# A change to a kernel

A Trainium2 kernel in raw Bass. Each change is traced through the code before it is run; then its result is given, and at the end why.

## The inputs

From the reference program:

~~~python
D_MODEL = 1024
BATCH = 1
SEQ = 512
DEPTH = 1
HEAD_DIM = 64
DSA_HEADS = 8
DIFF_HEADS = 4
DIFF_DIM = 64
IDX_HEADS = 8
IDX_DIM = 64
TOPK_MAX = 256
D_FF = 4 * D_MODEL
ROPE_THETA = 10000.0
EPS = 1e-6
Q_BLOCK = 128
NEG = -1e30
DSA_W = DSA_HEADS * HEAD_DIM
DIFF_W = DIFF_HEADS * 2 * DIFF_DIM
MIX_W = DSA_W + DIFF_W
IN_SIZES = (DSA_W, DSA_W, DSA_W,
            IDX_HEADS * IDX_DIM, IDX_DIM, IDX_HEADS,
            DIFF_W, DIFF_W, DIFF_W)
IN_COLS = int(sum(IN_SIZES))
SPLIT_POINTS = tuple(int(v) for v in np.cumsum(IN_SIZES)[:-1])
f32 = jnp.float32
N_HEADS_ATTN = 8
N_KV_HEADS = 2
HEAD_DIM_ATTN = 64
ATTN_GROUP = N_HEADS_ATTN // N_KV_HEADS
WINDOW = 128
ATTN_BLOCK = WINDOW
N_REL_BUCKETS = 32
REL_MAX_DISTANCE = 128
N_HEADS_MLSTM = 4
HEAD_DIM_MLSTM = 128
MLSTM_CHUNK = 64
CONV_WIDTH = 5
ATTN_Q_W = N_HEADS_ATTN * HEAD_DIM_ATTN
ATTN_KV_W = N_KV_HEADS * HEAD_DIM_ATTN
MLSTM_W = N_HEADS_MLSTM * HEAD_DIM_MLSTM
MLSTM_GATE_W = 2 * 2 * N_HEADS_MLSTM
def setup_inputs(seed=0):
    out = dict(first_inputs(seed))
    for name, value in second_inputs(seed + 1).items():
        if name != "x":
            out[name + "_2"] = value
    return out
def setup_inputs(seed=0):
    import zlib
    import numpy as np
    out = dict(_drawn_inputs(seed))
    spreads = {}
    factors = {'g_post_mix': 2.721,
     'g_pre_mlp': 2.857,
     'g_post_mlp': 2.903,
     'lambda_q1': 8.0,
     'norm1_g_2': 8.0,
     'attn_q_gain_2': 8.0,
     'attn_k_gain_2': 8.0,
     'attn_sink_2': 8.0,
     'rel_bias_table_2': 2.926,
     'mlstm_conv_b_2': 64.0,
     'mlstm_out_gain_2': 8.0,
     'merge_b_2': 8.0,
     'norm2_g_2': 4.714,
     'b_router_group_2': 5.27,
     'b_router_expert_2': 7.163}
    for name, (base, spread) in spreads.items():
        noise = np.random.default_rng([zlib.crc32(name.encode()), seed]).standard_normal(out[name].shape)
        drawn = base * np.exp(spread * noise) if base else spread * noise
        out[name] = __import__('jax').numpy.asarray(drawn.astype(out[name].dtype))
    for name, factor in factors.items():
        out[name] = (out[name] * factor).astype(out[name].dtype)
    return out
~~~

## The kernel

This version passes the check below. Parts that the changes do not touch are left out, as marked.

~~~python
import math
from contextlib import ExitStack
import numpy as np
import concourse.bass as bass
from concourse import mybir
F32 = mybir.dt.float32
I32 = mybir.dt.int32
ALU = mybir.AluOpType
ACT = mybir.ActivationFunctionType
AX = mybir.AxisListType
P = 128
D = 1024
SEQ = 512
NT = SEQ // P
KT = D // P
# ... lines 16 to 28 left out
NE, NG, EPG = 32, 4, 8
BLK = 96
NBLK = -(-SEQ // BLK)
N_SMALL = 15
MAXJOBS = 2 * SEQ // BLK
# ... lines 34 to 37 left out
def build(nc, io, out):
    ctx = ExitStack()
    with ctx:
        def sb(name, shape, dt=F32):
            return ctx.enter_context(nc.sbuf_tensor(name, shape, dt))
        def sem(name):
            return ctx.enter_context(nc.semaphore(name))
        ps = ctx.enter_context(nc.psum_tensor("ps", [P, 8, 512], F32))
# ... lines 46 to 54 left out
        stage = sb("stage", [P, 2, D])
        smb = sb("smb", [P, 4, 512])
        ptb = sb("ptb", [P, 2, 512])
        gb = sb("gb", [P, D])
        ident = sb("ident", [P, P])
# ... lines 60 to 71 left out
        ss, std, rstd = col(16), col(16), col(16)
# ... lines 73 to 104 left out
        gw = [gb[:, a:b] for a, b in ((0, 64), (64, 352), (352, 448), (448, 736))]
# ... lines 106 to 119 left out
        N_VECS = 3 * KT + 4 + 1 + 8 + 16 + 8 * CONV
# ... lines 121 to 125 left out
        sink = sb("sink", [P, 8])
        gqk = sb("gqk", [P, 2])
# ... lines 128 to 134 stand in the diff
        br = sb("br", [P, NG + NE])
        lg = cbuf[:, 0:NT * (NG + NE)].rearrange("p (i c) -> p i c", i=NT)
# ... lines 137 to 142 left out
        idsT = cbuf[0:BLK, 1024:1024 + BLOCKS].bitcast(I32)
        idcol = sb("idcol", [BLK, 3], I32)
        jobs = sb("jobs", [1, MAXJOBS], I32)
# ... lines 146 to 170 left out
        place_hot = cbuf[:, 1280:1280 + 2 * NT * BLK].rearrange("p (n r) -> p n r", n=2 * NT)
        block_tok, from_block = (cbuf[:, a:a + 2 * NT * BLOCKS].rearrange("p (n b) -> p n b", n=2 * NT)
                                 for a in (1280 + 2 * NT * P, 1280 + 2 * NT * (P + BLOCKS)))
        j_le = smb[0:1, 2, 0:MAXJOBS * NE].rearrange("p (j e) -> p j e", e=NE)
# ... lines 175 to 182 stand in the diff
        l_dram = nc.dram_tensor("bias_scratch", (8, P, 512), F32, kind="Internal").ap()
        w1, w2 = io["w_in"][0], io["w_in_2"][0]
# ... lines 185 to 189 left out
        chunks += [cols_of(io["w_out"][0], 512 * h, 512) for h in range(2)]
# ... lines 191 to 199 left out
        def gates_view(c):
            return ring[c % 2][:, KT * 256:KT * 272].rearrange("p (k n) -> p k n", k=KT)
# ... lines 202 to 213 left out
        turn_src, turn_done, turn_evac = sem("turn_src"), sem("turn_done"), sem("turn_evac")
# ... lines 215 to 237 left out
            sem("em_ready"))
        mb_done, nmd_done, wexp_done, qk_done, sw_done, num_done, hsum_done = (
# ... lines 240 to 246 stand in the diff
            sem("sel_ready"), sem("rank_done"), sem("slots_ready"), sem("y_zero"))
        wr_load, masks_ready = sem("wr_load"), sem("masks_ready")
        fetches = sem("fetches")
        idT_done, ids_ready, job_ready = sem("idT_done"), sem("ids_ready"), sem("job_ready")
        wg_load = [sem(f"wg_load{s}") for s in range(2)]
        wu_load = [sem(f"wu_load{s}") for s in range(2)]
# ... lines 253 to 263 stand in the diff
        G1 += [("ki", 1, 0, kiT), ("wi", 1, 0, None)]
        N_IDX_FROM = len(G1)
        for chunk, dst in ((2, qdT), (3, kdT)):
            G1 += [("rope", chunk, c, dst[:, c, :]) for c in range(4)]
        G1 += [("val", 4, i, vd[:, i, :]) for i in range(NT)]
        for chunk, dst in ((5, qaT), (6, kaT)):
            G1 += [("rope", chunk, c, dst[:, c, :]) for c in range(4)]
# ... lines 271 to 279 left out
        def idx_part(g):
            n = 3 * (g - N_IDX_FROM)
            return list(enumerate(IDX))[n:n + 3] if n >= 0 else []
        IDX_END = N_IDX_FROM + len(IDX) // 3
        units = []
        for i in range(NT):
# ... lines 286 to 288 left out
            for h in range(4):
                maps = [(qdT[64 * c:64 * c + 64, h, i * P:(i + 1) * P], kdT[64 * c:64 * c + 64, h, 0:w], cm)
                        for c in range(2)]
                diffs.append(dict(maps=maps, w=w, k0=0, v=vd, vc=(h * P, (h + 1) * P), oc=(h * P, (h + 1) * P),
                                  kind="diff", tile=i, h=h, g=2 * i, dc=16 * i + 2 * h, last=h == 3, scale=HD ** -0.5))
            for h in range(8):
                r = 64 * (h % 2)
                m = cm if i == 0 else dmask[:, i - 1, 0:w]
                topks.append(dict(maps=[(qaT[r:r + 64, h // 2, i * P:(i + 1) * P], kaT[r:r + 64, h // 2, 0:w], m)],
                                  w=w, k0=0, v=va, vc=(h * HD, (h + 1) * HD), oc=(h * HD, (h + 1) * HD), g=2 * i + 1,
                                  kind="topk", tile=i, h=h, dc=16 * i + 8 + h, last=h == 7, scale=HD ** -0.5))
# ... lines 300 to 303 left out
        for n in range(NT):
            lo, hi = max(0, n - 1), min(NT, n + 2)
            for h in range(8):
# ... lines 307 to 309 left out
                units.append(dict(maps=[(qT[r:r + 64, h // 2, n * P:(n + 1) * P], kdup[r:r + 64, kv, lo * P:hi * P],
                                         bias[:, h, off:off + w])],
                                  w=w, k0=lo, v=va2, vc=(kv * HD, (kv + 1) * HD), oc=(h * HD, (h + 1) * HD),
                                  kind="window", tile=n, h=h, g=2 * NT + n, dc=16 * NT + 8 * n + h, last=h == 7,
# ... lines 314 to 329 left out
        for half in range(2):
# ... lines 331 to 344 left out
        def _(sp):
            for i in range(NT):
                sp.dma_start(x[:, i, :], io["x"][0, i * P:(i + 1) * P, :]).then_inc(x_load[i], 16)
            def load(c, src):
                if c >= 2:
                    sp.wait_ge(*chunk_done[c - 2])
                k, n = src.shape[1], src.shape[2]
                sp.dma_start(ring_view(c, k, n), src).then_inc(ring_load[c % 2], 16)
# ... lines 353 to 355 left out
            for name, pattern in VECS:
                src = io[name][0].rearrange(pattern, p=P)
                sp.dma_start(vec_rows[row:row + src.shape[0], :], src).then_inc(gain_load, 16)
# ... lines 359 to 365 left out
            def small_in(dst, src):
                smalls.append(dst)
                sp.dma_start(dst, src, allow_slow_non_contiguous=True).then_inc(small_load, 16)
            for n, name in enumerate(("lambda_q1", "lambda_k1", "lambda_q2", "lambda_k2")):
                small_in(lam_in[:, n, :], bcast(io[name][0]))
            small_in(rope[:, 0, :], io["rope_cos"])
            small_in(rope[:, 1, :], io["rope_sin"])
            small_in(gateb[:, :], bcast(io["mlstm_gate_b_2"][0].rearrange("a b c -> (a b c)")))
            small_in(sink[:, :], bcast(io["attn_sink_2"][0]))
            for h in range(2):
                small_in(gqk[64 * h:64 * h + 64, 0:1], io["attn_q_gain_2"][0].rearrange("(p o) -> p o", o=1))
                small_in(gqk[64 * h:64 * h + 64, 1:2], io["attn_k_gain_2"][0].rearrange("(p o) -> p o", o=1))
            small_in(btab[:, :], io["rel_bias_table_2"])
            small_in(br[:, 0:NG], bcast(io["b_router_group_2"][0]))
            small_in(br[:, NG:NG + NE], bcast(io["b_router_expert_2"][0]))
# ... lines 381 to 385 left out
            with sp.Fori(0, 3) as it:
                for s in range(2):
                    sp.wait_ge(up_done, it * 8 + 4 * (s + 1))
                    sp.dma_start(ring_view(s, KT, 512), up_cols(bass.ds(it * 1024 + (2 + s) * 512, 512))
                                 ).then_inc(ring_load[s], 16)
            for n in range(8):
                half, q = n // 4, n % 4
                load(C_DOWN + n, io["w_down"][0][q * 1024:(q + 1) * 1024, half * 512:(half + 1) * 512]
                     .rearrange("(k p) c -> p k c", p=P))
            for n, src in enumerate(chunks2):
                load(C_P2 + n, src)
                if C_P2 + n == C_GATES:
                    sp.dma_start(gates_view(C_GATES), cols_of(w2, GM, 16)).then_inc(gates_load, 16)
            for half in range(2):
# ... lines 400 to 403 left out
                sp.wait_ge(*chunk_done[c - 2])
                for j, (name, sm) in enumerate((("w_branch_attn_2", ring_load[c % 2]), ("w_branch_mlstm_2", branch_load))):
                    sp.dma_start(ring[c % 2][:, j * 2048:(j + 1) * 2048].rearrange("p (k n) -> p k n", k=4),
                                 io[name][0][:, half * 512:(half + 1) * 512].rearrange("(k p) c -> p k c", p=P)
                                 ).then_inc(sm, 16)
            for half in range(2):
# ... lines 410 to 416 stand in the diff
                sp.dma_start(views[0][j], source[j][0]).then_inc(loads[j][0], 16)
            slot_free = {c % 2: chunk_done[c] for c in (C_WO2, C_WO2 + 1)}
            first = C_WO2 % 2
            for j in (2, first, 1 - first):
                sp.wait_ge(*(slot_free[j] if j < 2 else (u_done, 8)))
                if j == 1 - first:
                    sp.wait_ge(turn_evac, 48)
                sp.dma_start(views[1][j], source[j][1]).then_inc(loads[j][1], 16)
# ... lines 425 to 442 stand in the diff
            sp.wait_ge(out_store, 16 * NT)
        @block.gpsimd
        def _(pool):
# ... lines 446 to 450 left out
            for t, v in ((ident, 0.0), (cmask, 0.0), (fmask, 0.0), (ones, 0.0)):
                then(pool.memset(t[:, :], v))
            then(pool.affine_select(out=ident[:, :], in_=ident[:, :], compare_op=ALU.not_equal, fill=1.0,
# ... lines 454 to 466 left out
            pool.dma_start(gb[:, :], io["g_post_mix"].partition_broadcast(P).rearrange("p o d -> p (o d)")).then_inc(gb_load, 16)
            pool.wait_ge(x_ready, 4)
            pool.dma_start(y_dram[NE * BLK:ROWS, :].rearrange("(s j) (q c) -> s (j q) c", s=BLK, c=256),
                           cmask[0:BLK, 0:256].unsqueeze(1).broadcast_to([BLK, 4 * MAXJOBS, 256])).then_inc(y_zero, 16)
            pool.dma_start(gb[:, :], io["g_post_mlp"].partition_broadcast(P).rearrange("p o d -> p (o d)")).then_inc(gb_load, 16)
# ... lines 472 to 482 left out
            skew = bass.AP(tensor=l_dram.tensor, offset=P - 1, ap=[[511, P], [P * 512, 8], [1, 3 * P]])
            pool.dma_start(bias, skew).then_inc(bias_load, 16)
# ... lines 485 to 491 stand in the diff
            then(pool.memset(ltri, 0.0))
            pool.affine_select(out=ltri, in_=ltri, compare_op=ALU.is_ge, fill=1.0,
# ... lines 494 to 498 left out
            def fetch(e, s):
                pool.tensor_copy(idcol[:, s:s + 1], idsT[:, bass.ds(e, 1)]).then_inc(idcol_ready, 1)
                pool.wait_ge(idcol_ready, e + 1)
                pool.sem_inc(fetches, 1)
                pool.indirect_dma_start(out=xs[0:BLK, s, :], out_offset=None, in_=h_dram,
                                        in_offset=bass.IndirectOffsetOnAxis(ap=idcol[:, s:s + 1], axis=0)).then_inc(gather[s], 16)
            for e in range(2):
# ... lines 506 to 514 stand in the diff
                    pool.tensor_copy(idcol[:, 2:3], idsT[:, bass.ds(j + NE, 1)]).then_inc(ov["id"], 1)
                    pool.wait_ge(ov["id"], j + 1)
                    pool.sem_inc(fetches, 1)
                    pool.indirect_dma_start(out=xs[0:BLK, 0, :], out_offset=None, in_=h_dram,
                                            in_offset=bass.IndirectOffsetOnAxis(ap=idcol[:, 2:3], axis=0)).then_inc(ov["gather"], 16)
                    pool.wait_ge(ov["store"], j * 16 + 16)
            for s in range(2):
                pool.wait_ge(y_store[s], 16 * (NE // 2))
            for c in range(2):
                for i in range(NT):
                    pool.indirect_dma_start(out=yg[c][:, i, :], out_offset=None, in_=y_dram,
                                            in_offset=bass.IndirectOffsetOnAxis(ap=ipos[:, c, i:i + 1], axis=0),
                                            bounds_check=ROWS - 1).then_inc(y_gather[c][i], 16)
        @block.tensor
        def _(pe):
# ... lines 530 to 536 left out
            def turn(n, tiles=range(NT)):
                for i in tiles:
                    src = (mix if n in (T_MIX, T_BR) else None)
                    if n in NORM:
                        pe.wait_ge(turn_src, 4 * NORM[n] + i + 1)
# ... lines 542 to 546 left out
                    for half in range(2):
                        b = (2 * i + half) % 4
                        take(b)
                        for k in range(4):
                            f = (4 * half + k) * P
                            t = src[:, i, f:f + P] if src is not None else stage[:, i % 2, f:f + P]
                            ins = pe.transpose(ps[:, b, k * P:(k + 1) * P], t, ident[:, :])
# ... lines 554 to 561 left out
            def group(bank, wait, value):
                take(bank)
                free_when[bank] = (wait, value)
            pe.wait_ge(gain_load, 16 * len(VECS))
            pe.transpose(ps[:, 7, 0:N_VECS], vec_rows, ident[0:N_VECS, 0:N_VECS]).then_inc(vecs_done, 1)
# ... lines 567 to 674 left out
            with pe.Fori(0, 4) as it:
                for s in range(2):
                    pe.wait_ge(ring_load[s], it * 16 + 16 * ((C_UP + s) // 2 + 1))
                    for j in range(4):
                        f = 4 * s + j
                        pe.wait_ge(up_free, it * 8 + (f + 1))
# ... lines 681 to 804 left out
            def merge_gates(half):
                for br_ in range(2):
                    c = C_MERGE + 3 * half + br_
                    use_chunk(c)
                    for j in range(4):
                        gs = 8 * half + 4 * br_ + j
                        group(4 + gs % 4, gate_sig, gs + 1)
                        for k in range(KT):
                            ins = pe.matmul(ps[:, 4 + gs % 4, :], ring_view(c, KT, 512)[:, k, j * P:(j + 1) * P],
                                            hT[:, k, :], start=(k == 0), stop=(k == KT - 1))
                        ins.then_inc(proj_done, 1)
            bo = 0
            for half in range(2):
# ... lines 818 to 824 left out
                for j in range(4):
                    for br_ in range(2):
                        bank = (2 * bo + br_) % 4
                        group(bank, u_done, bo + 1)
# ... lines 829 to 835 left out
            pe.wait_ge(u_done, 8)
# ... lines 837 to 840 left out
            for i in range(NT):
# ... lines 842 to 844 left out
                for k in range(KT):
                    ins = pe.matmul(ps[:, 4, i * (NG + NE):(i + 1) * (NG + NE)], hT[:, k, i * P:(i + 1) * P],
                                    wr[:, k, :], start=(k == 0), stop=(k == KT - 1))
# ... lines 848 to 857 left out
            for n in range(2 * NT):
                ins = pe.matmul(ps[0:BLK, 6, 0:BLOCKS], place_hot[:, n, :], block_tok[:, n, :],
# ... lines 860 to 863 left out
            def turn_tokens(src, ready_sem):
                for k in range(KT):
                    ins = pe.transpose(ps[:, k // 4, (k % 4) * BLK:(k % 4 + 1) * BLK],
# ... lines 867 to 927 stand in the diff
            steps = [0]
            def then(ins):
# ... lines 930 to 932 left out
            def sumsq(i, src, out_col, done, n_done):
                act.activation(ptb[:, :, :], src, ACT.Square, accum_out=out_col).then_inc(done, 1)
                act.wait_ge(done, n_done)
# ... lines 936 to 963 left out
            for g, (kind, _, _, dst) in enumerate(G1):
                bank = 4 + g % 4
                if kind in ("rope", "ki"):
# ... lines 967 to 969 left out
                    for r in range(4 if kind == "rope" else 2):
                        ins = act.activation(ptb[32 * r:32 * r + 32, swaps % 2, :],
                                             ps[32 * (r ^ 1):32 * (r ^ 1) + 32, bank, :], ACT.Copy)
                    ins.then_inc(swap_done, 1)
                    swaps += 1
                    if kind == "ki":
                        act.wait_ge(rope_done, swaps)
                        act.activation(kiT[64:128, :], kiT[0:64, :], ACT.Copy).then_inc(ki_dup, 1)
                elif kind == "val":
                    act.wait_ge(proj_done, g + 1)
                    act.activation(dst, ps[:, bank, :], ACT.Copy).then_inc(val_done, 1)
# ... lines 981 to 987 left out
            def attention(us):
# ... lines 989 to 999 left out
                def take_turned(un):
# ... lines 1001 to 1004 left out
                    act.activation(ptb[:, u % 2, 0:un["w"]], ps[:, 4 + u % 2, 0:un["w"]], ACT.Copy).then_inc(pt_ready, 1)
# ... lines 1006 to 1028 left out
            with act.Fori(0, 4) as it:
                for f in range(8):
                    act.wait_ge(up_done, it * 8 + (f + 1))
                    act.activation(smb[:, f % 4, :], ps[:, 4 + f % 4, :], ACT.Relu).then_inc(up_relu, 1)
            act.wait_ge(up_free, FT + 4)
            act.dma_start(onehot, io["bucket_onehot"]).then_inc(onehot_load, 16)
            act.dma_start(wmask, io["window_mask"]).then_inc(onehot_load, 16)
            y_norm_then(1, T_N1)
            convs = vms = qn = oms = 0
            def silu(c):
                act.wait_ge(conv_done, c + 1)
                act.activation(qkT[:, c, :], qkT[:, c, :], ACT.Silu, bias=convb[:, c:c + 1]).then_inc(qk_ready, 1)
# ... lines 1041 to 1046 left out
            for g, (kind, _, c) in enumerate(G2):
# ... lines 1048 to 1059 left out
                if kind == "conv":
                    act.activation(convin[:, convs, 2:514], src, ACT.Copy).then_inc(conv_in, 1)
# ... lines 1062 to 1070 left out
                elif kind in ("qnorm", "knorm"):
# ... lines 1072 to 1074 left out
                    act.activation(stage[:, 0, (qn % 2) * 512:(qn % 2) * 512 + 512], src, ACT.Square).then_inc(sq_done, 1)
                    if qn >= 2:
                        head_std(qn - 1)
                elif kind == "va2":
                    act.activation(va2[:, :, :].rearrange("p i c -> p (i c)"), src, ACT.Copy).then_inc(va2_done, 1)
                    head_std(5)
                    act.wait_ge(qkn_done, 5)
                    act.activation(kdup[64:128, 0, :], kdup[0:64, 0, :], ACT.Copy).then_inc(kdup_done, 1)
                    act.activation(kdup[0:64, 1, :], kdup[64:128, 1, :], ACT.Copy).then_inc(kdup_done, 1)
# ... lines 1084 to 1105 left out
            for a in range(NT + 1):
                if a < NT:
                    if a >= 2:
                        act.wait_ge(mss_done, a - 1)
                    act.activation(stage[:, a % 2, 0:512], mix[:, a, 512:1024], ACT.Square).then_inc(msq_done, 1)
# ... lines 1111 to 1116 left out
            for half in range(2):
                for br_ in range(2):
                    for j in range(4):
# ... lines 1120 to 1122 left out
                        if half:
                            act.wait_ge(u_done, j + 1)
                        b_ = 8 * br_ + 4 * half + j
                        act.activation(gates[:, br_, j, :], ps[:, bank, :], ACT.Sigmoid, bias=mergeb[:, b_:b_ + 1]
                                       ).then_inc(gate_sig, 1)
            for a in range(NT + 1):
                if a < NT:
                    norm(T_N2, a)
                if a >= 1:
                    i = a - 1
                    act.wait_ge(turn_src, 4 * NORM[T_N2] + i + 1)
                    act.dma_start(h_dram[i * P:(i + 1) * P, :], stage[:, i % 2, :]).then_inc(h_store[i % 2], 16)
            for n in range(2):
                act.wait_ge(r_exp, n + 1)
                if n == 0:
# ... lines 1138 to 1153 stand in the diff
            with act.Fori(1, NE // 2) as it:
                for s in range(2):
                    expert(it * 2 + s, s, it)
            act.wait_ge(job_ready, 1)
            for s in range(2):
                act.wait_ge(y_store[s], 16 * (NE // 2))
# ... lines 1160 to 1172 stand in the diff
        def _(dve):
            steps = [0]
# ... lines 1175 to 1181 left out
            def take_turned(n, i):
                for half in range(2):
# ... lines 1184 to 1187 left out
                    dst = (yT if n == T_BR else hT)[:, 4 * half:4 * half + 4, i * P:(i + 1) * P]
                    if n == T_N2 or (n == T_BR and half == 0):
                        dve.tensor_copy(dst, src).then_inc(turn_evac, 1)
                    elif n == T_BR:
                        then(dve.tensor_tensor(dst, src, bc(gcol[:, 4, 4:8], P), ALU.mult))
                        dve.tensor_tensor(dst, dst, sigT[:, :, i * P:(i + 1) * P], ALU.mult).then_inc(turn_evac, 1)
                    else:
                        gi = {T_PRE: 0, T_MIX: 1, T_MLP: 2, T_N1: 3}[n]
                        dve.tensor_tensor(dst, src, bc(gcol[:, gi, 4 * half:4 * half + 4], P), ALU.mult
                                          ).then_inc(turn_evac, 1)
            def norm_stage(n, i):
                q = 4 * NORM[n] + i
                dve.wait_ge(std_done, q + 1)
                then(dve.reciprocal(rstd[:, q:q + 1], std[:, q:q + 1]))
                if i >= 2:
                    dve.wait_ge(turn_done, 8 * n + 2 * (i - 2) + 2)
# ... lines 1204 to 1211 stand in the diff
            def norm(n):
                for a in range(NT + 1):
# ... lines 1214 to 1217 left out
            def add_normed(e, n, i):
# ... lines 1219 to 1223 left out
                st = stage[:, i % 2, :]
                then(dve.scalar_tensor_tensor(out=st.rearrange("p (a b) -> p a b", a=2), in0=ps[:, 2 * i:2 * i + 2, :],
                                              scalar=rsty[:, q:q + 1], in1=gb[:, :].rearrange("p (a b) -> p a b", a=2),
# ... lines 1227 to 1231 left out
            for dst, at, n in ((gcol[:, 0, :], 0, 8), (gcol[:, 2, :], 8, 8), (gcol[:, 3, :], 16, 8), (gcol[:, 4, 4:8], 24, 4),
                               (gcol[:, 5, 0:1], 28, 1), (convb[:, :], 29, 8), (mergeb[:, :], 37, 16)):
                dve.tensor_copy(dst, ps[:, 7, at:at + n])
# ... lines 1235 to 1259 left out
            for g, (kind, _, _, dst) in enumerate(G1):
# ... lines 1261 to 1372 left out
            with dve.Fori(0, 4) as it:
                for f in range(8):
                    dve.wait_ge(up_relu, it * 8 + (f + 1))
# ... lines 1376 to 1477 left out
            def head_sum(r):
# ... lines 1479 to 1487 left out
                for b_ in range(2):
                    dst = mix[:, 2 * b_:2 * b_ + 2, at]
# ... lines 1490 to 1524 left out
            for half in range(2):
                for j in range(4):
                    bo = 4 * half + j
                    dve.wait_ge(y_done, 16 + bo + 1)
                    dve.wait_ge(gate_sig, 8 * half + 4 + j + 1)
# ... lines 1530 to 1532 left out
                    dve.tensor_tensor(a_, a_, b_, ALU.add).then_inc(u_done, 1)
# ... lines 1534 to 1571 left out
            for c, hot in enumerate((r_h1, r_h2)):
# ... lines 1573 to 1593 left out
            then(dve.tensor_scalar(r_ov, r_ov, float(NE - 1), float(BLK), ALU.add, ALU.mult))
            ranks = ps[:, 5, 0:NT * NE].rearrange("p (i e) -> p i e", i=NT)
            over = msel[:, 2, :, :]
            then(dve.tensor_scalar(over, ranks, float(BLK), None, ALU.is_ge))
# ... lines 1598 to 1612 left out
            then(dve.tensor_scalar(r_blk, r_blk, -1.0, float(-BLK), ALU.add, ALU.mult))
            then(dve.tensor_tensor(r_blk, r_blk, rows8, ALU.add))
            dve.tensor_tensor(place_hot, bc(r_blk, BLK), iot[:, 0:BLK].unsqueeze(1).broadcast_to([P, 2 * NT, BLK]),
                              ALU.is_equal).then_inc(slots_ready, 1)
            dve.wait_ge(idT_done, 1)
            dve.tensor_copy(idsT[:, :], ps[0:BLK, 6, 0:BLOCKS]).then_inc(ids_ready, 1)
# ... lines 1619 to 1621 left out
                                   bc(iot[0:1, 0:MAXJOBS], NE), ALU.is_le))
            then(dve.tensor_reduce(j_ex, j_le, AX.X, ALU.add))
# ... lines 1624 to 1654 stand in the diff
                    if c:
                        dve.wait_ge(add_done, i + 1)
# ... lines 1657 to 1678 left out
def kernel(**inputs):
# ... lines 1680 to 1682 left out
    arrays, io = {}, {}
    given = {name: np.ascontiguousarray(inputs[name]) for name in _INS}
    for name, a in {**given, **shape_constants()}.items():
        arrays[f"in_{name}"] = a
        io[name] = nc.dram_tensor(f"in_{name}", a.shape, mybir.dt.from_np(a.dtype), kind="ExternalInput").ap()
    out = nc.dram_tensor("out_x", (1, SEQ, D), F32, kind="ExternalOutput").ap()
    build(nc, io, out)
    r = _run(nc, [arrays], core_ids=[0])
    return r.results[0]["out_x"]
~~~

## The check

Each version is built for the chip and then run in the instruction-level simulator with its race detector on. The run must end, and the outputs must be finite and agree with the reference within bounds. A version can fail by a data race, a semaphore race, a deadlock, NaN or inf, wrong values, a read of memory that it has not written, or a refusal by the build. The simulator fills memory that was never written with NaN and refuses most reads of bytes that still belong to an earlier tile.

## Change 1, to the kernel above

~~~diff
--- before.py
+++ after.py
@@ -128,7 +128,7 @@
         mergeb = sb("mergeb", [P, 16])
         btab = sb("btab", [NE, 8])
         yTw = yT[:, :, :].rearrange("p a b -> p (a b)")
-        late = 32 * BLK
+        late = 3456
         wr = smb[:, 0, 0:KT * (NG + NE)].rearrange("p (k e) -> p k e", k=KT)
         ltri = yTw[:, late:late + P]
         allone = yTw[:, late + P:late + 2 * P]
@@ -175,8 +175,10 @@
         xs = mix[:, 0:2, :]
         ys = mix[:, 2:4, :]
         xsT = yTw[:, 0:16 * BLK].rearrange("p (s k t) -> p s k t", s=2, k=KT)
-        hTe = yTw[:, 16 * BLK:24 * BLK].rearrange("p (s k t) -> p s k t", s=2, k=4)
-        sg = yTw[:, 24 * BLK:32 * BLK].rearrange("p (s k t) -> p s k t", s=2, k=4)
+        hTa = yTw[:, 1536:1792].rearrange("p (k t) -> p k t", k=4)
+        hTb = yTw[:, 1792:1920].rearrange("p (k t) -> p k t", k=4)
+        sga, sgb = yTw[64:128, 1920:2432], yTw[64:128, 2432:2688]
+        hida, hidb = yTw[64:128, 2688:3200], yTw[64:128, 3200:3456]
         yg = [hT[:, :, :].rearrange("p (a c) t -> p a (c t)", a=4), expert_w[0][0].rearrange("p (a c) -> p a c", a=4)]
         h_dram = nc.dram_tensor("h_scratch", (SEQ, D), F32, kind="Internal").ap()
         y_dram = nc.dram_tensor("y_scratch", (ROWS, D), F32, kind="Internal").ap()
@@ -240,7 +242,7 @@
             sem("mb_done"), sem("nmd_done"), sem("wexp_done"), sem("qk_done"), sem("sw_done"),
             sem("num_done"), sem("hsum_done"))
         msq_done, mss_done, mstd_done, mnorm_done = sem("msq_done"), sem("mss_done"), sem("mstd_done"), sem("mnorm_done")
-        gate_done, gate_sig, u_done = sem("gate_done"), sem("gate_sig"), sem("u_done")
+        gate_sig, u_done = sem("gate_sig"), sem("u_done")
         logits_done, r_exp, r_exp_done = sem("logits_done"), sem("r_exp"), sem("r_exp_done")
         h_store = [sem(f"h_store{s}") for s in range(2)]
         sel_ready, rank_done, slots_ready, y_zero = (
@@ -253,11 +255,11 @@
         wd_load = [sem(f"wd_load{s}") for s in range(2)]
         gather = [sem(f"gather{s}") for s in range(2)]
         y_store = [sem(f"y_store{s}") for s in range(2)]
-        idcol_ready, xt_done, xT_ready, gu_done, silu_done, hte_ready, down_done, ys_ready = (
-            sem("idcol_ready"), sem("xt_done"), sem("xT_ready"), sem("gu_done"), sem("silu_done"),
-            sem("hte_ready"), sem("down_done"), sem("ys_ready"))
-        ov = {n: sem(f"over_{n}") for n in
-              ("wg", "wu", "wd", "id", "gather", "xt", "xT", "gu", "silu", "hte", "down", "ys", "store", "free")}
+        idcol_ready = sem("idcol_ready")
+        EXPERT = ("xt", "xT", "gua", "gub", "silua", "silub", "hida", "hidb", "hta", "htb", "hTa", "hTb",
+                  "downa", "downb", "ysa", "ysb")
+        ex = {n: sem(f"ex_{n}") for n in EXPERT}
+        ov = {n: sem(f"over_{n}") for n in ("wg", "wu", "wd", "id", "gather", "store", "free")}
         y_gather = [[sem(f"y_gather{c}_{i}") for i in range(NT)] for c in range(2)]
         add_done, out_store = sem("add_done"), sem("out_store")
         G1 = [("rope", 0, c, qiT[:, c, :]) for c in range(4)]
@@ -410,7 +412,8 @@
                 load(C_WO2 + half, cols_of(io["w_out_2"][0], 512 * half, 512))
             names = ("w_expert_gate_2", "w_expert_up_2", "w_expert_down_2")
             views = [[expert_w[s][j].rearrange("p (k n) -> p k n", k=k) for j, k in enumerate((8, 8, 4))] for s in range(2)]
-            source = [io[nm_].rearrange("l e (k p) n -> (l e) p k n", p=P) for nm_ in names]
+            source = [io[nm_].rearrange("l e (p k) n -> (l e) p k n", p=P) for nm_ in names[:2]]
+            source += [io[names[2]].rearrange("l e (k p) n -> (l e) p k n", p=P)]
             loads = (wg_load, wu_load, wd_load)
             sp.wait_ge(turn_evac, 40)
             for j in range(3):
@@ -425,18 +428,18 @@
             with sp.Fori(0, NE // 2 - 1) as it:
                 for s in range(2):
                     e = it * 2 + (2 + s)
-                    for j, used in enumerate((gate_done, gu_done, down_done)):
+                    for j, used in enumerate((ex["gub"], ex["gub"], ex["downb"])):
                         sp.wait_ge(used, it * 2 + (s + 1))
                         sp.dma_start(views[s][j], source[j][e]).then_inc(loads[j][s], 16)
             sp.wait_ge(job_ready, 1)
-            sp.wait_ge(down_done, NE)
+            sp.wait_ge(ex["downb"], NE)
             n = sp.value_load(njobs[0:1, 0:1], min_val=0, max_val=MAXJOBS)
             with sp.If(n > 0):
                 with sp.Fori(0, n) as j:
-                    ex = sp.value_load(jobs[0:1, bass.ds(j, 1)], min_val=0, max_val=NE - 1)
+                    which = sp.value_load(jobs[0:1, bass.ds(j, 1)], min_val=0, max_val=NE - 1)
                     sp.wait_ge(ov["free"], j + 1)
                     for q, nm_ in enumerate(("wg", "wu", "wd")):
-                        sp.dma_start(views[0][q], source[q][ex]).then_inc(ov[nm_], 16)
+                        sp.dma_start(views[0][q], source[q][which]).then_inc(ov[nm_], 16)
             for i in range(NT):
                 sp.wait_ge(add_done, NT + i + 1)
                 sp.dma_start(out[0, i * P:(i + 1) * P, :], x[:, i, :]).then_inc(out_store, 16)
@@ -485,7 +488,7 @@
             pool.wait_ge(hsum_done, 8)
             pool.dma_start(gb[:, :], io["norm2_g_2"].partition_broadcast(P).rearrange("p o d -> p (o d)")).then_inc(gb_load, 16)
             for dst, name in ((wr[:, :, 0:NG], "w_router_group_2"), (wr[:, :, NG:NG + NE], "w_router_expert_2")):
-                pool.dma_start(dst, io[name][0].rearrange("(k p) e -> p k e", p=P), allow_slow_non_contiguous=True
+                pool.dma_start(dst, io[name][0].rearrange("(p k) e -> p k e", p=P), allow_slow_non_contiguous=True
                                ).then_inc(wr_load, 16)
             pool.wait_ge(u_done, 8)
             then(pool.memset(allone, 1.0))
@@ -506,9 +509,9 @@
                 fetch(e, e)
             with pool.Fori(0, NE // 2 - 1) as it:
                 for s in range(2):
-                    pool.wait_ge(xt_done, it * 2 + (s + 1))
+                    pool.wait_ge(ex["xt"], it * 2 + (s + 1))
                     fetch(it * 2 + (2 + s), s)
-            pool.wait_ge(xt_done, NE)
+            pool.wait_ge(ex["xt"], NE)
             n = pool.value_load(njobs[0:1, 0:1], min_val=0, max_val=MAXJOBS)
             with pool.If(n > 0):
                 with pool.Fori(0, n) as j:
@@ -867,61 +870,97 @@
                                        src[:, k * P:(k + 1) * P], ident[0:BLK, 0:BLK])
                 ins.then_inc(ready_sem, 1)
             wviews = [[expert_w[s][j].rearrange("p (k n) -> p k n", k=k) for j, k in enumerate((8, 8, 4))] for s in range(2)]
-            def products(s, part, bank):
-                for j in range(4):
-                    for k in range(KT):
-                        ins = pe.matmul(ps[:, bank, j * BLK:(j + 1) * BLK], wviews[s][part][:, k, j * P:(j + 1) * P],
-                                        xsT[:, s, k, :], start=(k == 0), stop=(k == KT - 1))
-                return ins
-            def down(s, bank):
-                for half in range(2):
-                    for k in range(4):
-                        ins = pe.matmul(ps[0:BLK, bank + half, :], hTe[:, s, k, :],
+            def gate_up_a(s, x_slot, done):
+                for k in range(KT):
+                    for part in range(2):
+                        ins = pe.matmul(ps[64 * part:64 * part + 64, 2, :], xsT[:, x_slot, k, 0:64], wviews[s][part][:, k, :],
+                                        start=(k == 0), stop=(k == KT - 1))
+                ins.then_inc(done, 1)
+            def gate_up_b(s, x_slot, done):
+                for k in range(KT):
+                    for q in range(4):
+                        ins = pe.matmul(ps[32 * q:32 * q + 32, 3, 0:256], xsT[:, x_slot, k, 64:BLK],
+                                        wviews[s][q // 2][:, k, 256 * (q % 2):256 * (q % 2) + 256],
+                                        start=(k == 0), stop=(k == KT - 1))
+                ins.then_inc(done, 1)
+            def turn_hidden_a(done):
+                for k in range(4):
+                    ins = pe.matmul(ps[:, 6, 64 * k:64 * k + 64], hida[:, k * P:(k + 1) * P], ident[64:128, 64:128],
+                                    start=True, stop=True, is_transpose=(k > 0))
+                ins.then_inc(done, 1)
+            def turn_hidden_b(done):
+                for k in range(2):
+                    ins = pe.matmul(ps[:, 7, 64 * k:64 * k + 64], hidb[:, k * P:(k + 1) * P], ident[64:128, 64:128],
+                                    start=True, stop=True, is_transpose=(k > 0))
+                ins.then_inc(done, 1)
+            def down_a(s, done):
+                for k in range(4):
+                    for half in range(2):
+                        ins = pe.matmul(ps[64 * half:64 * half + 64, 4, :], hTa[:, k, :],
                                         wviews[s][2][:, k, half * 512:(half + 1) * 512], start=(k == 0), stop=(k == 3))
-                return ins
+                ins.then_inc(done, 1)
+            def down_b(s, done):
+                for k in range(4):
+                    for q in range(4):
+                        ins = pe.matmul(ps[32 * q:32 * q + 32, 5, 0:256], hTb[:, k, :],
+                                        wviews[s][2][:, k, q * 256:(q + 1) * 256], start=(k == 0), stop=(k == 3))
+                ins.then_inc(done, 1)
             def expert(e, s, turns_of, first=False, last=False):
-                pe.wait_ge(xT_ready, e + 1)
-                if not first:
-                    pe.wait_ge(hte_ready, e)
+                pe.wait_ge(ex["xT"], e + 1)
                 pe.wait_ge(wg_load[s], turns_of * 16 + 16)
-                products(s, 0, 2).then_inc(gate_done, 1)
                 pe.wait_ge(wu_load[s], turns_of * 16 + 16)
-                products(s, 1, 3).then_inc(gu_done, 1)
+                gate_up_a(s, s, ex["gua"])
+                gate_up_b(s, s, ex["gub"])
+                pe.wait_ge(ex["hida"], e + 1)
+                turn_hidden_a(ex["hta"])
                 if not last:
                     t = 1 - s
                     pe.wait_ge(gather[t], (turns_of + s) * 16 + 16)
-                    turn_tokens(xs[0:BLK, t, :], xt_done)
-                pe.wait_ge(hte_ready, e + 1)
+                    turn_tokens(xs[0:BLK, t, :], ex["xt"])
+                pe.wait_ge(ex["hidb"], e + 1)
+                turn_hidden_b(ex["htb"])
+                pe.wait_ge(ex["hTa"], e + 1)
                 pe.wait_ge(wd_load[s], turns_of * 16 + 16)
-                down(s, 4 + 2 * s).then_inc(down_done, 1)
+                if not first:
+                    pe.wait_ge(ex["ysa"], e)
+                    pe.wait_ge(ex["ysb"], e)
+                down_a(s, ex["downa"])
+                pe.wait_ge(ex["hTb"], e + 1)
+                down_b(s, ex["downb"])
             pe.wait_ge(gather[0], 16)
-            turn_tokens(xs[0:BLK, 0, :], xt_done)
+            turn_tokens(xs[0:BLK, 0, :], ex["xt"])
             for e in range(2):
                 expert(e, e, 0, first=(e == 0))
             with pe.Fori(1, NE // 2 - 1) as it:
                 for s in range(2):
-                    pe.wait_ge(ys_ready, it * 2 + (s - 1))
                     expert(it * 2 + s, s, it)
             for s in range(2):
-                pe.wait_ge(ys_ready, NE - 2 + s - 1)
                 expert(NE - 2 + s, s, NE // 2 - 1, last=(s == 1))
             pe.wait_ge(job_ready, 1)
-            pe.wait_ge(ys_ready, NE)
+            pe.wait_ge(ex["ysa"], NE)
+            pe.wait_ge(ex["ysb"], NE)
             n = pe.value_load(njobs[0:1, 0:1], min_val=0, max_val=MAXJOBS)
             pe.sem_inc(ov["free"], 1)
             with pe.If(n > 0):
                 with pe.Fori(0, n) as j:
                     pe.wait_ge(ov["gather"], j * 16 + 16)
-                    turn_tokens(xs[0:BLK, 0, :], ov["xt"])
-                    pe.wait_ge(ov["xT"], j + 1)
+                    turn_tokens(xs[0:BLK, 0, :], ex["xt"])
+                    pe.wait_ge(ex["xT"], j + (NE + 1))
                     pe.wait_ge(ov["wg"], j * 16 + 16)
-                    products(0, 0, 2)
                     pe.wait_ge(ov["wu"], j * 16 + 16)
-                    products(0, 1, 3).then_inc(ov["gu"], 1)
-                    pe.wait_ge(ov["hte"], j + 1)
+                    gate_up_a(0, 0, ex["gua"])
+                    gate_up_b(0, 0, ex["gub"])
+                    pe.wait_ge(ex["hida"], j + (NE + 1))
+                    turn_hidden_a(ex["hta"])
+                    pe.wait_ge(ex["hidb"], j + (NE + 1))
+                    turn_hidden_b(ex["htb"])
+                    pe.wait_ge(ex["hTa"], j + (NE + 1))
                     pe.wait_ge(ov["wd"], j * 16 + 16)
-                    down(0, 4).then_inc(ov["down"], 1)
-                    pe.wait_ge(ov["ys"], j + 1)
+                    down_a(0, ex["downa"])
+                    pe.wait_ge(ex["hTb"], j + (NE + 1))
+                    down_b(0, ex["downb"])
+                    pe.wait_ge(ex["ysa"], j + (NE + 1))
+                    pe.wait_ge(ex["ysb"], j + (NE + 1))
                     pe.sem_inc(ov["free"], 1)
         @block.scalar
         def _(act):
@@ -1138,16 +1177,22 @@
                     act.activation(r_ge, r_gd, ACT.Exp).then_inc(r_exp_done, 1)
                 else:
                     act.activation(r_x2, r_dv, ACT.Exp).then_inc(r_exp_done, 1)
+            def hidden_silu(n):
+                act.wait_ge(ex["gua"], n)
+                act.activation(sga, ps[0:64, 2, :], ACT.Silu).then_inc(ex["silua"], 1)
+                act.wait_ge(ex["gub"], n)
+                act.activation(sgb, ps[0:64, 3, 0:256], ACT.Silu).then_inc(ex["silub"], 1)
+            def rows_a(n, s):
+                act.wait_ge(ex["downa"], n)
+                act.activation(ys[0:64, s, 0:512], ps[0:64, 4, :], ACT.Copy)
+                act.activation(ys[0:64, s, 512:1024], ps[64:128, 4, :], ACT.Copy).then_inc(ex["ysa"], 1)
             def expert(e, s, turns_of, first=False):
-                act.wait_ge(gate_done, e + 1)
-                act.activation(sg[:, s, :, :].rearrange("p k t -> p (k t)"), ps[:, 2, 0:4 * BLK], ACT.Silu
-                               ).then_inc(silu_done, 1)
-                act.wait_ge(down_done, e + 1)
+                hidden_silu(e + 1)
                 if not first:
                     act.wait_ge(y_store[s], turns_of * 16)
-                act.activation(ys[0:BLK, s, :].rearrange("p (a b) -> p a b", a=2), ps[0:BLK, 4 + 2 * s:6 + 2 * s, :],
-                               ACT.Copy).then_inc(ys_ready, 1)
-                act.wait_ge(ys_ready, e + 1)
+                rows_a(e + 1, s)
+                act.wait_ge(ex["ysa"], e + 1)
+                act.wait_ge(ex["ysb"], e + 1)
                 act.dma_start(y_dram[bass.ds(e * BLK, BLK), :], ys[0:BLK, s, :]).then_inc(y_store[s], 16)
             for e in range(2):
                 expert(e, e, 0, first=True)
@@ -1160,13 +1205,10 @@
             n = act.value_load(njobs[0:1, 0:1], min_val=0, max_val=MAXJOBS)
             with act.If(n > 0):
                 with act.Fori(0, n) as j:
-                    act.wait_ge(ov["gu"], j + 1)
-                    act.activation(sg[:, 0, :, :].rearrange("p k t -> p (k t)"), ps[:, 2, 0:4 * BLK], ACT.Silu
-                                   ).then_inc(ov["silu"], 1)
-                    act.wait_ge(ov["down"], j + 1)
-                    act.activation(ys[0:BLK, 0, :].rearrange("p (a b) -> p a b", a=2), ps[0:BLK, 4:6, :],
-                                   ACT.Copy).then_inc(ov["ys"], 1)
-                    act.wait_ge(ov["ys"], j + 1)
+                    hidden_silu(j + (NE + 1))
+                    rows_a(j + (NE + 1), 0)
+                    act.wait_ge(ex["ysa"], j + (NE + 1))
+                    act.wait_ge(ex["ysb"], j + (NE + 1))
                     act.dma_start(y_dram[bass.ds(j * BLK + NE * BLK, BLK), :], ys[0:BLK, 0, :]).then_inc(ov["store"], 16)
                     act.wait_ge(ov["store"], j * 16 + 16)
         @block.vector
@@ -1204,8 +1246,10 @@
                     if n == T_N2:
                         dve.wait_ge(h_store[i % 2], 16 * (i // 2))
                 if n == T_N2:
-                    dve.scalar_tensor_tensor(out=stage[:, i % 2, :], in0=x[:, i, :], scalar=rstd[:, q:q + 1],
-                                             in1=gb[:, :], op0=ALU.mult, op1=ALU.mult).then_inc(turn_src, 1)
+                    dve.scalar_tensor_tensor(out=stage[:, i % 2, :].rearrange("p (k q) -> p q k", k=KT),
+                                             in0=x[:, i, :].rearrange("p (q k) -> p q k", k=KT), scalar=rstd[:, q:q + 1],
+                                             in1=gb[:, :].rearrange("p (q k) -> p q k", k=KT),
+                                             op0=ALU.mult, op1=ALU.mult).then_inc(turn_src, 1)
                 else:
                     dve.tensor_scalar(stage[:, i % 2, :], x[:, i, :], rstd[:, q:q + 1], None, ALU.mult
                                       ).then_inc(turn_src, 1)
@@ -1624,31 +1668,62 @@
             then(dve.tensor_scalar(j_ex, j_ex, float(NE - 1), None, ALU.min))
             then(dve.tensor_copy(jobs[:, :], j_ex))
             dve.sem_inc(job_ready, 1)
-            def turned_tokens(s, wait, value, ready):
-                dve.wait_ge(wait, value)
+            def turned_tokens(s, n):
+                dve.wait_ge(ex["xt"], n)
                 for half in range(2):
                     ins = dve.tensor_copy(xsT[:, s, 4 * half:4 * half + 4, :],
                                           ps[:, half, 0:4 * BLK].rearrange("p (k t) -> p k t", k=4))
-                ins.then_inc(ready, 1)
-            def hidden(s, wait, value, ready, products_done):
-                dve.wait_ge(wait, value)
-                dve.wait_ge(products_done, value)
-                dve.tensor_tensor(hTe[:, s, :, :].rearrange("p k t -> p (k t)"), sg[:, s, :, :].rearrange("p k t -> p (k t)"),
-                                  ps[:, 3, 0:4 * BLK], ALU.mult).then_inc(ready, 1)
-            turned_tokens(0, xt_done, 1, xT_ready)
-            with dve.Fori(0, NE // 2 - 1) as it:
+                ins.then_inc(ex["xT"], 1)
+            def hidden_a(n):
+                dve.wait_ge(ex["silua"], n)
+                dve.wait_ge(ex["gua"], n)
+                dve.tensor_tensor(hida, sga, ps[64:128, 2, :], ALU.mult).then_inc(ex["hida"], 1)
+            def hidden_b(n):
+                dve.wait_ge(ex["silub"], n)
+                dve.wait_ge(ex["gub"], n)
+                dve.tensor_tensor(hidb, sgb, ps[64:128, 3, 0:256], ALU.mult).then_inc(ex["hidb"], 1)
+            def turned_hidden_a(n):
+                dve.wait_ge(ex["hta"], n)
+                dve.tensor_copy(hTa, ps[:, 6, 0:256].rearrange("p (k t) -> p k t", k=4)).then_inc(ex["hTa"], 1)
+            def turned_hidden_b(n):
+                dve.wait_ge(ex["htb"], n)
+                dve.tensor_copy(hTb.rearrange("p (h k) t -> p h k t", h=2),
+                                ps[:, 7, 0:128].rearrange("p (k h t) -> p h k t", k=2, h=2)).then_inc(ex["hTb"], 1)
+            def rows_b(s, n):
+                dve.wait_ge(ex["downb"], n)
+                for q in range(4):
+                    ins = dve.tensor_copy(ys[64:BLK, s, 256 * q:256 * q + 256], ps[32 * q:32 * q + 32, 5, 0:256])
+                ins.then_inc(ex["ysb"], 1)
+            def expert(e, s, turns_of, first=False, last=False):
+                hidden_a(e + 1)
+                hidden_b(e + 1)
+                turned_hidden_a(e + 1)
+                if not last:
+                    turned_tokens(1 - s, e + 2)
+                turned_hidden_b(e + 1)
+                if not first:
+                    dve.wait_ge(y_store[s], turns_of * 16)
+                rows_b(s, e + 1)
+            turned_tokens(0, 1)
+            for e in range(2):
+                expert(e, e, 0, first=True)
+            with dve.Fori(1, NE // 2 - 1) as it:
                 for s in range(2):
-                    e = it * 2 + s
-                    hidden(s, silu_done, e + 1, hte_ready, gu_done)
-                    turned_tokens(1 - s, xt_done, e + 2, xT_ready)
-            hidden(0, silu_done, NE - 1, hte_ready, gu_done)
-            turned_tokens(1, xt_done, NE, xT_ready)
-            hidden(1, silu_done, NE, hte_ready, gu_done)
+                    expert(it * 2 + s, s, it)
+            for s in range(2):
+                expert(NE - 2 + s, s, NE // 2 - 1, last=(s == 1))
             n = dve.value_load(njobs[0:1, 0:1], min_val=0, max_val=MAXJOBS)
             with dve.If(n > 0):
+                for s in range(2):
+                    dve.wait_ge(y_store[s], 16 * (NE // 2))
                 with dve.Fori(0, n) as j:
-                    turned_tokens(0, ov["xt"], j + 1, ov["xT"])
-                    hidden(0, ov["silu"], j + 1, ov["hte"], ov["gu"])
+                    n = j + (NE + 1)
+                    turned_tokens(0, n)
+                    hidden_a(n)
+                    hidden_b(n)
+                    turned_hidden_a(n)
+                    turned_hidden_b(n)
+                    rows_b(0, n)
             for c in range(2):
                 for i in range(NT):
                     dve.wait_ge(y_gather[c][i], 16)
~~~

### Trace

**Step 1. Hunks in order.**
- `late` goes from 3072 to 3456 in `yTw`, moving `ltri` and `allone`.
- `hTe`, `sg` become `hTa`, `hTb`, `sga`, `sgb`, `hida`, `hidb` in `yTw`.
- `gate_done` is dropped. The `EXPERT` dictionary `ex` (16 semaphores) replaces eight names less `idcol_ready`; `ov` shrinks from 14 to 7.
- SP: gate and up weights load as `(p k)`, down as `(k p)`; waits use `ex["gub"]`, `ex["downb"]`; local `ex` becomes `which`.
- Pool: router weights load as `(p k)`; waits use `ex["xt"]`.
- PE: tokens become stationary; banks 2 and 3 for gate/up, 6 and 7 for hidden transposes, 4 and 5 for down.
- ACT: silu on partitions 0:64, rows 0:64 of `ys`.
- DVE: T_N2 writes a permuted `stage`; new hidden, turned and `rows_b` code.

**Step 2. Layout of `yTw`.** `xsT` ends at 16*96 = 1536. `hTa` is 4*64 = 256, to 1792. `hTb` is 4*32 = 128, to 1920. `sga` to 2432, `sgb` to 2688, `hida` to 3200, `hidb` to 3456. Then `ltri` to 3584 and `allone` to 3712. With KT*SEQ = 4096 columns this fits with no overlap. Lines 137 to 142 are left out, so another user of `late` cannot be checked.

**Step 3. Does the feature permutation agree everywhere?** `stage` column k*128+q receives feature q*8+k, from `in0` and `in1` both viewed `(q k)`. The transpose of column block k puts feature p*8+k at partition p. Gate/up weights `(p k)` put row p*8+k at partition p, block k, and `wr` does the same. `h_dram` is stored from the same `stage`, so gathered rows carry the same order. The residual `x` is only read here. All three consumers match.

**Step 4. Gate/up values.** In `gate_up_a`, part 0 writes partitions 0:64 and part 1 writes 64:128 of bank 2, interleaved over k, each with its own `start`. Does the second start wipe the first's bits? The Trainium skill's PSUM page says a first matmul clears only the bank × quadrants it writes; these are quadrants 0,1 and 2,3. `gate_up_b` uses one quadrant per q in bank 3, also separate. Column positions 0/32/64/96 are the legal ones. For b, gate sits at partitions 0:64 as (h t) and up at 64:128 in the same order. `sgb` is on 64:128, and `hidb = sgb * ps[64:128,3,0:256]` pairs equal rows. ACT writes from partition 0 to 64, as `kiT[64:128]` from `kiT[0:64]` shows is expressible; both starts are on quadrant boundaries.

**Step 5. Hidden transposes.** `hida[:, k*P:(k+1)*P]` is K=64 on partitions 64:128, and `ident[64:128, 64:128]` is a true 64×64 identity on the same partitions. The output is 128×64 at column 64k. k = 0 as an ordinary matmul and k > 0 as a transpose both give in.T; fp32 output, nothing accumulates, columns disjoint. For b, hidden column is 256h + 128k + p, hence chunk 2h+k; the copy maps `(k h t)` to `(h k) t`, so chunk index h*2+k is right. The down weight's `(k p)` matches it.

**Step 6. Down rows.** `down_a` half 0 goes to partitions 0:64, half 1 to 64:128 of bank 4; `rows_a` places them at columns 0:512 and 512:1024 of rows 0:64. `down_b` q goes to 32q; `rows_b` places it at 256q of rows 64:96. All 96 rows of 1024 are written before the store, which waits `ysa` and `ysb`. Two writes behind one increment on ACT or DVE rest on a strict FIFO queue, as the Trainium skill's PSUM page puts it.

**Step 7. PSUM reuse.** For expert e: bank 2 is rewritten after PE waited `hida >= e`, which itself followed `silua`; bank 3 after `hidb >= e`; bank 6 after `hTa >= e`; bank 7 after `hTb >= e`; banks 0 and 1 after `xT >= e+1`; banks 4 and 5 after `ysa`, `ysb >= e`. Expert 0: bank 6 held the ids, bank 5 the ranks. PE writes them only after `hida >= 1` from DVE, which comes after DVE's reads in its own queue. DVE reads bank 2 only after `silua`, so ACT and DVE do not meet there; the same holds for bank 3.

**Step 8. SBUF reuse.** `hida` for e+1 is written after `gua >= e+2`, later on PE than `turn_hidden_a(e)`, and matmuls complete in order. `sga`, `sgb` for e+1 follow the same `gua`, which PE issues only after `hida` and `hidb` reached e+1. `hTa` waits the next `hta`, issued after `down_a(e)`; `hTb` likewise. `xsT[1-s]` is rewritten after `hidden_b` saw `gub >= e+1`, past the last reader e-1. `ys[64:96,s]`: DVE waits `y_store[s]` at turns*16: 0 for e=0,1 (skipped), 16 for e=2, 240 for e=30.

**Step 9. Can the wait graph cycle?** At e=0: PE gua, gub; ACT silua, silub; DVE hida, hidb; PE hta, then tokens of 1; DVE hTa, xT=2; PE htb; DVE hTb; PE downa, downb; ACT ysa, DVE ysb; ACT store. e=1: PE's `hida >= 2` needs ACT past that store, which needs only `downa` and `downb` already issued. A middle e=16 repeats with `gather[1] >= 8*16+16`. Last, e=31: no tokens turned; `xt` ends at 1+31 = 32 = NE. Pool's and SP's 15 trips each wait `it*2+(s+1)`. No cycle.

**Step 10. Overflow jobs.** Counts continue at j+33 on every `ex` semaphore. `n = j + (NE + 1)` rebinds a Python name after `Fori(0, n)` got its bound. DVE waits `y_store` 256 before the first `rows_b`; for j=1, gather waits `ov["store"]`, PE waits gather, DVE waits `xt`, so `ys` is free. Weight reload waits `free`, raised after `ysa`, `ysb`. The first `sem_inc` follows `ysa`, `ysb >= NE`, so matmuls are finished.

**Step 11. Names and count.** Semaphores: removed 1+8+14 = 23, added 1+16+7 = 24, so one more. The total is not printed and cannot be formed. `ex` is no longer assigned inside `sp`. Unseen lines using `gate_done`, `hTe` or `sg` cannot be ruled out, but all printed uses are replaced. `hida`'s inputs start on partition 64 both, and only one is in PSUM.

**Step 12. Weighing.** No printed line leads to a fault. The riskiest new access is DVE writing `ys[64:BLK, s]`, a store source ACT used to own alone; `dve.wait_ge(y_store[s], turns_of * 16)` closes it, with the gather chain in the jobs. Residual risk is the builder's rules on column tiles and the one extra semaphore. The forecast is a pass.

Verdict before the run: it passes the check (chance of passing: 80 in 100).

### Result

The version passed the check. It also gave the right result on a Trainium2 chip.

## Why change 1 passed

A near version failed with a data race:

~~~text
PsumBankConflict: PSUM bank conflict (core 0): PE WRITE(ps) and the earlier DVE READ(ps) both use PSUM bank 6, partitions 0-31, and nothing orders them: the earlier instruction is DVE instruction #1012 and engine PE is only synchronized with DVE instructions through #1011.
Prior Instruction I-7156 : DVE TensorCopy wait:S[ex_hta]>=1 out=[dt.float32@yT_set+1536:[[4096, 128], [1, 256]]] in=[dt.float32@ps_set+3072:[[4096, 128], [1, 256]]]  update:S[ex_hTa]++1
[cut]
~~~

From that version to this one:

~~~diff
--- before.py
+++ after.py
@@ -886,9 +886,11 @@
             def turn_hidden_a(done):
                 for k in range(4):
-                    ins = pe.transpose(ps[:, 6, 64 * k:64 * k + 64], hida[:, k * P:(k + 1) * P], ident[64:128, 64:128])
+                    ins = pe.matmul(ps[:, 6, 64 * k:64 * k + 64], hida[:, k * P:(k + 1) * P], ident[64:128, 64:128],
+                                    start=True, stop=True, is_transpose=(k > 0))
                 ins.then_inc(done, 1)
             def turn_hidden_b(done):
                 for k in range(2):
-                    ins = pe.transpose(ps[:, 6, 256 + 64 * k:256 + 64 * k + 64], hidb[:, k * P:(k + 1) * P], ident[64:128, 64:128])
+                    ins = pe.matmul(ps[:, 7, 64 * k:64 * k + 64], hidb[:, k * P:(k + 1) * P], ident[64:128, 64:128],
+                                    start=True, stop=True, is_transpose=(k > 0))
                 ins.then_inc(done, 1)
             def down_a(s, done):
@@ -1687,5 +1689,5 @@
                 dve.wait_ge(ex["htb"], n)
                 dve.tensor_copy(hTb.rearrange("p (h k) t -> p h k t", h=2),
-                                ps[:, 6, 256:384].rearrange("p (k h t) -> p h k t", k=2, h=2)).then_inc(ex["hTb"], 1)
+                                ps[:, 7, 0:128].rearrange("p (k h t) -> p h k t", k=2, h=2)).then_inc(ex["hTb"], 1)
             def rows_b(s, n):
                 dve.wait_ge(ex["downb"], n)
~~~

The easiest place to break is the pair of hidden transposes. In `expert`, PE waits `ex["hidb"], e + 1`, runs `turn_hidden_b`, and only then waits `ex["hTa"], e + 1`. DVE runs `hidden_a`, `hidden_b`, then `turned_hidden_a`, which reads bank 6. So nothing orders that read with PE's second set of transposes. It is safe because `turn_hidden_b` writes `ps[:, 7, 64 * k:64 * k + 64]` and `turned_hidden_b` reads `ps[:, 7, 0:128]`. Bank 6 is rewritten only by the next `turn_hidden_a`, after PE has passed the `hTa` wait.

The near version put the second set at columns 256 to 383 of bank 6. Its message names the earlier read: the TensorCopy waiting `ex_hta` >= 1 and incrementing `ex_hTa`, which is `turned_hidden_a` for expert 0. The PE write is likely `turn_hidden_b`, and #1011, the last DVE instruction PE is synchronized with, is likely `hidden_b`. The columns are disjoint, but the bank and partitions 0-31 are shared.

The message supplies the rule that such a pair must be ordered. The PSUM page of the Trainium skill says the same by bank × quadrant, and says that a TensorE write against a VectorE read there raises `PSUM_COLLISION`. The diff also replaces `pe.transpose` by `pe.matmul`; the message does not bear on that edit.

The trace in hindsight. The forecast was right. Step 7 decided it: "bank 6 after `hTa >= e`; bank 7 after `hTb >= e`" are the orders that hold, though it did not say that one shared bank would race. Step 12 ranked the `ys[64:BLK, s]` write as riskiest; the near version broke at the hidden transposes instead.

Step 9 leaves links out in "needs only downa and downb already issued": ACT's store waits `ysa` and `ysb`, and DVE reaches `rows_b` only after `turned_tokens`, which waits `xt` at 2. PE has issued those turns already, so there is still no cycle.

The pass settles the doubts on column tiles and the one extra semaphore (23 removed, 24 added). Steps 2 and 11 left unprinted lines open; the pass settles these too for this build. Whether the overflow jobs ran is not shown.

To carry over. When one producer's PSUM output is split into two parts with separate semaphores, check for each part's write whether the other part's reader has been waited on; if not, the parts need different banks, or at least different quadrants, since disjoint columns do not help.
